# A change to a kernel

A Trainium2 kernel in raw Bass. Each change is traced through the code before it is run; then its result is given, and at the end why.

## The inputs

From the reference program:

~~~python
D_MODEL = 2048
BATCH = 1
SEQ = 512
DEPTH = 1
DEC_BATCH = 8
DEC_SEQ = 1
PAST_LEN = 2048
PAGE_SIZE = 128
HEAD_DIM = 128
N_HEADS = D_MODEL // HEAD_DIM
N_KV_HEADS = 4
KV_GROUP = N_HEADS // N_KV_HEADS
ATT_WIDTH = N_HEADS * HEAD_DIM
KV_WIDTH = N_KV_HEADS * HEAD_DIM
IDX_HEADS = 16
IDX_DIM = 128
IDX_SCALE = (IDX_HEADS * IDX_DIM) ** -0.5
TOPK_MAX = 256
Q_BLOCK = 128
POOL_WINDOWS = (2, 4, 8, 16)
POOL_GROUPS = 4
POOL_WIDTH = D_MODEL // 2
POOL_GROUP_DIM = POOL_WIDTH // POOL_GROUPS
POOL_STATE = max(POOL_WINDOWS) - 1
ROPE_THETA = 10000.0
EPS = 1e-6
IN_SIZES = (ATT_WIDTH, KV_WIDTH, KV_WIDTH, IDX_HEADS * IDX_DIM, IDX_DIM, IDX_HEADS,
            ATT_WIDTH, POOL_WIDTH, POOL_WIDTH, D_MODEL, D_MODEL)
IN_WIDTH = sum(IN_SIZES)
kernel_name = 'dsa_pool_gated_hybrid_step'
_drawn_inputs = setup_inputs
def setup_inputs(seed: int = 0) -> dict:
    key = jax.random.key(seed)
    ks = jax.random.split(key, 20)
    f = jnp.float32
    n_pages = PAST_LEN // PAGE_SIZE
    n_used = DEC_BATCH * n_pages
    n_pool = n_used + max(n_used // 4, 1)
    def nrm(k, shape, s):
        return jax.random.normal(k, shape, f) * s
    page_table = jax.random.permutation(ks[8], n_pool)[:n_used].reshape(DEC_BATCH, n_pages).astype(jnp.int32)
    return {
        'x_prompt': nrm(ks[0], (BATCH, SEQ, D_MODEL), 1.0),
        'x_sample': nrm(ks[1], (DEC_BATCH, DEC_SEQ, D_MODEL), 1.0),
        'c_prompt': nrm(ks[2], (BATCH, D_MODEL), 1.0),
        'c_sample': nrm(ks[3], (DEC_BATCH, D_MODEL), 1.0),
        'cache_k': nrm(ks[4], (DEPTH, n_pool, PAGE_SIZE, N_KV_HEADS, HEAD_DIM), 1.0),
        'cache_v': nrm(ks[5], (DEPTH, n_pool, PAGE_SIZE, N_KV_HEADS, HEAD_DIM), 1.0),
        'cache_kidx': nrm(ks[6], (DEPTH, n_pool, PAGE_SIZE, IDX_DIM), 1.0),
        'state_pool': nrm(ks[7], (DEPTH, DEC_BATCH, POOL_STATE, POOL_WIDTH), 1.0),
        'page_table': page_table,
        'g_norm': 1.0 + nrm(ks[9], (DEPTH, D_MODEL), 0.01),
        'w_ada': nrm(ks[10], (DEPTH, D_MODEL, 3 * D_MODEL), 0.5 * D_MODEL ** -0.5),
        'b_ada': nrm(ks[11], (DEPTH, 3 * D_MODEL), 0.01),
        'w_in': nrm(ks[12], (DEPTH, D_MODEL, IN_WIDTH), D_MODEL ** -0.5),
        'w_pool': nrm(ks[13], (DEPTH, POOL_GROUPS, POOL_GROUP_DIM, POOL_GROUP_DIM), POOL_GROUP_DIM ** -0.5),
        's_pool': 1.0 + nrm(ks[14], (DEPTH, POOL_WIDTH), 0.1),
        'w_a_proj': nrm(ks[15], (DEPTH, ATT_WIDTH, D_MODEL), ATT_WIDTH ** -0.5),
        'w_b_proj': nrm(ks[16], (DEPTH, POOL_WIDTH, D_MODEL), POOL_WIDTH ** -0.5),
        'w_out': nrm(ks[17], (DEPTH, D_MODEL, D_MODEL), D_MODEL ** -0.5),
        'g_final': 1.0 + nrm(ks[18], (D_MODEL,), 0.01),
    }
def setup_inputs(seed=0):
    import zlib
    import numpy as np
    out = dict(_drawn_inputs(seed))
    spreads = {}
    factors = {'g_norm': 5.916, 'b_ada': 4.969, 'g_final': 5.658}
    for name, (base, spread) in spreads.items():
        noise = np.random.default_rng([zlib.crc32(name.encode()), seed]).standard_normal(out[name].shape)
        drawn = base * np.exp(spread * noise) if base else spread * noise
        out[name] = __import__('jax').numpy.asarray(drawn.astype(out[name].dtype))
    for name, factor in factors.items():
        out[name] = (out[name] * factor).astype(out[name].dtype)
    return out
~~~

## The kernel

This version passes the check below. Parts that the changes do not touch are left out, as marked.

~~~python
from contextlib import ExitStack
import numpy as np
import concourse.bass as bass
import concourse.mybir as mybir
F32 = mybir.dt.float32
F32R = mybir.dt.float32r
BF16 = mybir.dt.bfloat16
U32 = mybir.dt.uint32
I32 = mybir.dt.int32
ALU = mybir.AluOpType
ACT = mybir.ActivationFunctionType
AX = mybir.AxisListType
P = 128
D = 2048
KT = D // P
SEQ = 512
NB = 8
TOK = SEQ + NB
HALF = TOK // 2
HEADS = 16
KVH = 4
# ... lines 22 to 29 left out
ATT_SCALE = P ** -0.5
IDX_SCALE = (HEADS * P) ** -0.5
MASKED = -1e30
TAKEN = -3e38
# ... lines 34 to 45 stand in the diff
S_AT = [(0, 0), (1, 0), (0, 128), (2, 0)]
PT_AT = {(qb, kb): sum(4 - k for k in range(kb)) + qb - kb for kb in range(4) for qb in range(kb, 4)}
class Chain:
    def __init__(self, eng, sem):
        self.eng, self.sem, self.base, self.k, self.per = eng, sem, 0, 0, None
    def count(self, ins):
        ins.then_inc(self.sem, 1)
        self.k += 1
    def step(self, ins):
        self.count(ins)
        self.eng.wait_ge(self.sem, self.at + self.k)
    at = 0
    def enter(self, i, first, per):
        self.base += self.k
        self.at = self.base + (i - first) * per
# ... lines 61 to 64 left out
        self.at, self.k = self.base, 0
ROW_GROUPS = (slice(0, 5, 4), slice(1, 2, 1), slice(2, 3, 1), slice(3, 4, 1))
def build(nc, t, out):
    ctx = ExitStack()
    sem_of = {}
    def sem(name):
        if name not in sem_of:
            sem_of[name] = ctx.enter_context(nc.semaphore(name))
        return sem_of[name]
    BASE = 16512
    def at(name, off, shape, dt=F32):
        size = int(np.prod(shape[1:])) * (2 if dt == BF16 else 4)
        assert off + size <= 229368 - BASE, (name, off, size)
        return nc.alloc_sbuf_tensor_at(name, shape, dt, offset=BASE + off)
# ... lines 79 to 84 left out
    A0 = 115712
# ... lines 86 to 92 stand in the diff
    xs = at("xs", A1, [NB, D])
    scoreS = at("scoreS", A1, [NB, PAST + 8])
    ys = at("ys", A1, [NB, D])
# ... lines 96 to 106 stand in the diff
    rows_cs = at("rows_cs", TAIL + 1664, [P, P])
    rows_cp = at("rows_cp", TAIL + 2176, [16, P])
    rows_b = at("rows_b", TAIL + 2688, [48, P])
    rows_gs = at("rows_gs", TAIL + 3200, [24, P])
# ... lines 111 to 116 left out
    qiT = [at(f"qiT{p}", A3 + 24672 + 2080 * p, [P, TOK]) for p in range(2)]
# ... lines 118 to 144 left out
    big1 = at("big1", A2, [P, KT, TOK])
    big2 = at("big2", A2 + 33280, [P, KT, TOK])
# ... lines 147 to 156 left out
    Z = A2 + 66560
# ... lines 158 to 162 left out
    ptf = at("ptf", TAIL + 2816, [NB, PAGES])
    pti = at("pti", TAIL + 2880, [NB, PAGES], I32)
    ksel = at("ksel", Z + 5216, [P, 2, 512])
# ... lines 166 to 176 stand in the diff
    gate_s = at("gate_s", A2 + 41472, [NB, D])
    gfin = at("gfin", A2 + 49664, [P, D])
    xch = at("xch", A2 + 57856, [P, 4, 512])
    sq_dump = at("sq_dump", Z + 8192, [P, 512])
    ssq = at("ssq", Z + 10240, [P, 5, 4])
# ... lines 182 to 187 left out
    mxq = misc[:, 88:92]
    nmq = misc[:, 92:96]
    sumq = misc[:, 96:100]
    rq = misc[:, 100:104]
    wiq = misc[:, 104:152]
    rcnt = misc[:, 152:216]
    own8 = misc[:, 216:224]
    wiD = misc[:, 224:232]
    sel8 = misc[0:16, 414:478]
    cT = misc[:, 240:384].rearrange("p (t b) -> p t b", b=9)
    newton = misc[:, 384:392]
# ... lines 199 to 204 stand in the diff
    ps = ctx.enter_context(nc.psum_tensor("ps", [P, 4, 512], F32))
    accv = [a[:, :, 0:HALF] for a in acc]
    modT = [acc[g % 2][:, 1, 128:200].rearrange("p (m t b) -> p m t b", m=2, b=9) for g in range(4)]
    xsT = acc[0][:, 1, 0:128].rearrange("p (t b) -> p t b", b=NB)
# ... lines 209 to 215 stand in the diff
    acc_free = [sem(f"acc_free{p}") for p in range(2)]
    S = sem
    w_in, w_ada, w_a, w_b, w_out = (t[n][0] for n in ("w_in", "w_ada", "w_a_proj", "w_b_proj", "w_out"))
    def cols(w, c):
        return w[:, bass.ds(c, P)].rearrange("(k p) n -> p k n", p=P)
    def quarter(w, kq, c):
        return w[kq * 512:(kq + 1) * 512, bass.ds(c, 512)].rearrange("(k p) n -> p k n", p=P)
    def halves(ap):
        return ap.rearrange("p (a n) -> p a n", a=2)
    block = ctx.enter_context(nc.Block())
    @block.sync
    def _(sp):
        def load(q, p, src, first=False):
            if not first:
                sp.wait_ge(lo_ready[p], q)
            k, n = src.shape[1], src.shape[2]
            dst = raw[p][:, 0:k * n].rearrange("p (k n) -> p k n", n=n)
            sp.dma_start(dst, src).then_inc(raw_landed[p], 16)
        def load_ada(u):
            if RING_USE[u]:
# ... lines 236 to 242 stand in the diff
                         (ident[:], t["k_ident"]),
                         (rows_b[:], t["b_ada"].rearrange("b (t p) -> (b t) p", p=P)),
                         (rows_gs[0:16, :], t["g_norm"].rearrange("b (t p) -> (b t) p", p=P)),
# ... lines 246 to 259 stand in the diff
            if u == ADA_UNITS - 4:
                sp.wait_ge(S("ring_done"), RING_LAST[0] + 1)
                load(Q_A, 0, cols(w_in, C_WI), first=True)
            if u == 1:
                sp.dma_start(xs[:], t["x_sample"].rearrange("b s d -> (b s) d")).then_inc(S("xs_landed"), 16)
# ... lines 265 to 273 stand in the diff
        sp.dma_start(cosT[:], t["k_cos"]).then_inc(S("rope_landed"), 16)
        sp.dma_start(sinT[:], t["k_sin"]).then_inc(S("rope_landed"), 16)
        with sp.Fori(0, 8) as i:
# ... lines 277 to 321 left out
        load(Q_F1, 1, cols(w_in, C_MA + P))
        with sp.Fori(1, 8) as i:
            load(Q_F1 + i, 0, cols(w_in, C_MA + 256 * i))
# ... lines 325 to 345 stand in the diff
                     ).then_inc(S("g_landed"), 16)
# ... lines 347 to 361 left out
    def _(pool):
# ... lines 363 to 367 left out
        pool.wait_ge(S("ring_done"), RING_LAST[4] + 1)
# ... lines 369 to 440 left out
    def _(act):
        def hi(q, p, first=False, n=2048):
            act.wait_ge(raw_landed[p], 16 * (q + 1))
            if not first:
                act.wait_ge(unit_done[p], q)
            nc.scalar.copy(whi[p][:, 0:n], raw[p][:, 0:n]).then_inc(hi_ready[p], 1)
        def root(n, c, summed, count):
# ... lines 448 to 454 stand in the diff
            act.wait_ge(S(f"x_landed{i}") if i < 4 else S("xs_landed"), 16)
            done = 0 if i == 4 else i + 1
            if done:
                act.wait_ge(S("ss_ready"), done)
            nc.scalar.activation(square_dump[0:n, :], x, ACT.Square, accum_out=ss[0:n, i:i + 1]
                                 ).then_inc(S("ss_ready"), 1)
            if i == 4:
                act.wait_ge(S("eps_ready"), 1)
            root(n, slice(i, i + 1), S("ss_ready"), done + 1)
        def x_columns(i):
            act.wait_ge(S("xT_done"), i + 1)
            for j in range(2):
                last = nc.scalar.copy(H[:, 4 * j:4 * j + 4, i * P:(i + 1) * P],
                                      ps[:, j, :].rearrange("p (k n) -> p k n", n=P))
# ... lines 469 to 477 stand in the diff
                nc.scalar.copy(act_hi[:, k, :], H[:, k, :]).then_inc(S("act_hi_ready"), 1)
# ... lines 479 to 500 stand in the diff
        def relu_scores(h, first=False):
# ... lines 502 to 512 left out
        relu_scores(0, first=True)
# ... lines 514 to 543 left out
        def body_c(h, first=False):
# ... lines 545 to 555 left out
            for b in range(4):
                bank, c = S_AT[b]
                w = (b + 1) * P
                last = nc.scalar.activation(prob[:, OFF[b]:OFF[b] + w], ps[:, bank, c:c + w], ACT.Exp,
                                            bias=nmq[:, b:b + 1], scale=ATT_SCALE, accum_out=sumq[:, b:b + 1])
# ... lines 561 to 565 left out
        body_c(0, first=True)
# ... lines 567 to 572 left out
        for g in range(4):
# ... lines 574 to 579 left out
            for j in range(2):
                act.wait_ge(unit_done[j], q + 2)
                if g or j:
                    act.wait_ge(S("pg_ready"), 2 * g + j)
                nc.scalar.activation(halves(e_back[:]), accv[j], ACT.Exp, scale=-1.0).then_inc(S("egb_ready"), 1)
                hi(q + 2, j)
                act.wait_ge(S("pg_ready"), 2 * g + j + 1)
                nc.scalar.copy(pool_hi[:, 2 * g + j, :], s_back[:]).then_inc(S("pool_hi_ready"), 1)
        act.wait_ge(S("pg_ready"), 8)
        def merge_b(j, first=False, n=1024):
# ... lines 590 to 593 left out
            nc.scalar.activation(halves(e_back[:]), accv[0], ACT.Exp, scale=-1.0).then_inc(acc_free[0], 1)
            hi(q + 1, 1, n=n)
        merge_b(0, first=True)
        with act.Fori(1, KT - 1) as j:
            merge_b(j)
# ... lines 599 to 605 stand in the diff
            for hf in range(2):
                act.dma_start(dst[:, hf, :], new[b:b + 1, :].broadcast_to([P, 512])).then_inc(landed, 16)
        for n in range(2 * (Q_F2 - Q_F1) + 1):
            if n == 3:
                act.wait_ge(S("out_front"), 6 * 16)
# ... lines 611 to 618 stand in the diff
                for k in range(8):
                    att_high(k)
            if n:
# ... lines 622 to 625 left out
                nc.scalar.activation(halves(e_back[:]), accv[p], ACT.Exp, scale=-1.0).then_inc(acc_free[p], 1)
            if 0 <= n - 5 < NB:
                act.wait_ge(S("sa_T"), n - 4)
                nc.scalar.copy(kselT[:, 0:2, :].rearrange("p a n -> p (a n)"), ps[:, 0, :]).then_inc(S("sa_ka"), 1)
                if n - 4 < NB:
                    new_rows(ksel, out["k_s"], n - 4, S("ksel_new"))
                if n > 5:
                    act.wait_ge(S("sa_pv"), n - 5)
# ... lines 634 to 640 left out
        act.wait_ge(unit_done[1], Q_G)
# ... lines 642 to 647 left out
        nc.scalar.copy(sm[:, :, 0:NB], big2[:, :, SEQ:TOK]).then_inc(S("sm_hi_ready"), 1)
        def out_squares(c, first=False, final=False):
# ... lines 650 to 654 left out
            for n, i in enumerate(order):
# ... lines 656 to 663 left out
                nc.scalar.activation(sq_dump[0:parts, :], src, ACT.Square,
                                     accum_out=ssq[0:parts, i, bass.ds(c, 1)]).then_inc(S("ssy_ready"), 1)
                if final and i:
                    norm_group(n - 1)
        def norm_group(g):
            rows = ROW_GROUPS[g]
            root(P, rows, S("ssy_sum"), g + 1)
            act.wait_ge(S("rstd_ready"), g + 1)
# ... lines 672 to 678 stand in the diff
        out_squares(3, final=True)
    @block.vector
    def _(dve):
        v = nc.vector
        chain = Chain(dve, sem("dve_chain"))
        step = chain.step
        def inverse_root(n, c, count):
            var, root, tmp = ss[0:n, c], rstd[0:n, c], newton[0:n, c]
            dve.wait_ge(S("root_ready"), count)
            step(v.tensor_scalar(var, var, 1.0 / D, EPS, ALU.mult, ALU.add))
            step(v.reciprocal(root, root))
            step(v.tensor_tensor(tmp, root, root, ALU.mult))
            step(v.tensor_tensor(tmp, tmp, var, ALU.mult))
# ... lines 692 to 699 stand in the diff
        step(last)
        pg = pgf[:].rearrange("p n b -> p (n b)")
        step(v.scalar_tensor_tensor(pg, pg, 32.0, lane.broadcast_to([P, 4 * NB]), ALU.mult, ALU.add))
        v.tensor_copy(pgr[:], pg).then_inc(S("pgr_ready"), 1)
        dve.wait_ge(S("rows_T"), 1)
# ... lines 705 to 711 stand in the diff
            step(inverse_root(P, slice(i, i + 1), i + 2))
            v.tensor_scalar(x_tok[:, i, :], x_tok[:, i, :], rstd[:, i:i + 1], None, ALU.mult
                            ).then_inc(S("xhat_ready"), 1)
        def x_columns(i):
            dve.wait_ge(S("xT_done"), i + 1)
            for j in range(2, 4):
# ... lines 718 to 735 stand in the diff
        dve.wait_ge(S("xT_dve"), 4)
# ... lines 737 to 740 left out
        def modulate(g):
# ... lines 742 to 744 left out
            dve.wait_ge(S("mod_T"), 2 * g + 2)
# ... lines 746 to 767 left out
        def rope(q, p, fills, dst, ready, ready_n):
# ... lines 769 to 773 left out
            dve.wait_ge(acc_free[p], fills + 1)
            v.tensor_tensor(dst, dst, swp[:], ALU.add).then_inc(ready, 1)
            dve.wait_ge(ready, ready_n)
        dve.wait_ge(unit_done[0], Q_A + 1)
        v.tensor_scalar(halves(wiT[:]), accv[0][0:HEADS], IDX_SCALE, None, ALU.mult).then_inc(acc_free[0], 1)
# ... lines 779 to 784 left out
        def add_scores(h, first=False):
# ... lines 786 to 793 left out
        def index_query(i, p, first=False):
            h = 2 * i + p
            if not first:
# ... lines 797 to 803 stand in the diff
        v.tensor_tensor(wiD, ps[:, 3, 48:56], own8, ALU.mult).then_inc(S("wiD_ready"), 1)
# ... lines 805 to 807 left out
        index_query(0, 1, first=True)
        add_scores(0, first=True)
# ... lines 810 to 868 left out
        def body_c(h, first=False):
            q = Q_C + h
# ... lines 871 to 877 stand in the diff
                pt_copy(h)
            step(v.max_index(idx8[:], max8[0:NB], a))
            chain.count(v.tensor_copy(idxS[:, bass.ds(8 * h, 8)], idx8[:]))
# ... lines 881 to 886 left out
            v.tensor_tensor(halves(silu_ga[:, h, :]), accv[1], halves(ebuf[:]), ALU.mult).then_inc(acc_free[1], 1)
            dve.wait_ge(acc_free[1], N_C + h + 1)
            v.tensor_copy(sgaS[:, h, :], silu_ga[:, h, SEQ:TOK]).then_inc(S("sga_ready"), 1)
# ... lines 890 to 896 left out
            v.tensor_scalar(nmq, mxq, -ATT_SCALE, None, ALU.mult).then_inc(S("nm_ready"), 1)
# ... lines 898 to 904 left out
        body_c(0, first=True)
# ... lines 906 to 968 left out
        with dve.Fori(0, KT) as j:
# ... lines 970 to 979 left out
            dve.wait_ge(unit_done[1], Q_E + j + 1)
            v.tensor_tensor(halves(big2[:, j, :]), accv[1], halves(s_back[:]), ALU.mult).then_inc(acc_free[1], 1)
# ... lines 982 to 996 left out
        def att_low(k):
            dve.wait_ge(S("att_hi_ready"), k + 1)
            v.tensor_tensor(act_lo[:, k, 0:SEQ], att_stage[k % STAGES][:], act_hi[:, k, 0:SEQ].bitcast(F32), ALU.subtract)
            v.tensor_tensor(act_lo[:, k, SEQ:TOK], attS[:, k, :], act_hi[:, k, SEQ:TOK].bitcast(F32), ALU.subtract
                            ).then_inc(S("att_split"), 1)
        for n in range(2 * (Q_F2 - Q_F1) + 1):
# ... lines 1003 to 1014 stand in the diff
            if n:
                i, p = (n - 1) // 2, (n - 1) % 2
                dve.wait_ge(acc_free[p], N_F1 + i + 1)
                step(v.tensor_scalar(e_back[:], e_back[:], 1.0, None, ALU.add))
                v.reciprocal(big1[:, n - 1, :], e_back[:]).then_inc(S("sma_ready"), 1)
# ... lines 1020 to 1024 left out
                v.tensor_copy(r[5], r[3]).then_inc(S("rowf_ready"), 1)
# ... lines 1026 to 1052 stand in the diff
                            ).then_inc(S("m_split"), 1)
# ... lines 1054 to 1061 stand in the diff
            v.tensor_tensor(y, ps[:, i, :], gate_p[:, bass.ds(512 * c, 512)], ALU.mult).then_inc(S("y_free"), 1)
            dve.wait_ge(S("y_free"), 4 * c + i + 1)
            v.tensor_tensor(y, y, xch[:, i, :], ALU.add).then_inc(S("y_added"), 1)
        def sample_halves(c, done, count):
            dve.wait_ge(done, count)
            v.tensor_copy(srow[:], acc[0][0:16, 0, :]).then_inc(S("srow_ready"), 1)
        def sample_rows(c):
# ... lines 1069 to 1071 left out
            v.tensor_tensor(y, y, srow[0:NB, :], ALU.add).then_inc(S("ys_added"), 1)
# ... lines 1073 to 1118 left out
    def _(pe):
        mm = nc.tensor.matmul
        def tile(q, p, fills, kt=KT, hi_=act_hi, lo_=act_lo, parts=None, free=True, between=None,
                 early=None):
            if free:
                pe.wait_ge(acc_free[p], fills)
            if early is None:
                pe.wait_ge(lo_ready[p], q + 1)
            else:
                pe.wait_ge(S("lo_early"), early)
            for k in range(kt):
                if early is not None and k == 8:
                    pe.wait_ge(lo_ready[p], q + 1)
                if parts is not None:
                    pe.wait_ge(parts, k + 1)
                wh, wl = whi[p][:, k * P:(k + 1) * P], wlo[p][:, k * P:(k + 1) * P]
                for n, (w, x) in enumerate(((wh, hi_), (wh, lo_), (wl, hi_))):
                    for a in range(2):
                        last = mm(acc[p][:, a, 0:HALF], w, x[:, k, a * HALF:(a + 1) * HALF],
                                  start=(k == 0 and n == 0), stop=(k == kt - 1 and n == 2))
                if k == kt - 1:
                    last.then_inc(unit_done[p], 1)
                if between is not None and k % 4 == 3:
# ... lines 1142 to 1182 stand in the diff
                if i:
                    pe.wait_ge(S("xT_act"), i)
                    pe.wait_ge(S("xT_dve"), i)
# ... lines 1186 to 1192 stand in the diff
        def score(h, p):
# ... lines 1194 to 1255 left out
        for j in range(8):
            if j >= 6:
                pe.wait_ge(S("kv_ready"), j - 1)
            tile(Q_B + j // 2, j % 2, N_B + j // 2, free=j < 6,
                 between=(lambda s: chunk_stages(4 * j - 4 + s)) if j else None)
# ... lines 1261 to 1264 left out
        tile(Q_C, 0, N_C, between=lambda s: chunk_stages(CHUNKS - 4 + s))
# ... lines 1266 to 1275 left out
        for kv in range(KVH):
            tr(ps[0:NB, 0, kv * P:(kv + 1) * P], kT[:, kv, SEQ:TOK], ident[:])
        for kv in range(KVH):
# ... lines 1279 to 1364 left out
        def keys_T(b):
            pe.wait_ge(S("ksel_landed"), 32 * (b + 1))
            for kv in range(KVH):
                for hf in range(2):
                    last = tr(ps[:, kv // 2, (kv % 2) * 256 + hf * P:(kv % 2) * 256 + (hf + 1) * P],
                              ksel[:, hf, kv * P:(kv + 1) * P], ident[:])
            last.then_inc(S("sa_T"), 1)
        def sample_logits(b):
# ... lines 1373 to 1398 stand in the diff
            if part == 1 and 0 <= n - 6 < NB:
                sample_prob_T(n - 6)
            if part == 2 and 0 <= n - 6 < NB:
# ... lines 1402 to 1416 stand in the diff
        def out_chunk(c, first=False, final=False):
# ... lines 1418 to 1423 left out
            for kq, i in products:
# ... lines 1425 to 1427 left out
                if kq == 0:
# ... lines 1429 to 1432 left out
                    elif i in (0, 4):
                        pe.wait_ge(acc_free[0], N_G)
                        pe.wait_ge(S("attS_ready"), NB)
# ... lines 1436 to 1459 left out
        out_chunk(0, first=True)
# ... lines 1461 to 1471 left out
def shape_constants():
# ... lines 1473 to 1480 left out
    return {
        "k_cos": np.concatenate([cos, cos]), "k_sin": np.concatenate([sin, -sin]),
        "k_ident": np.eye(P, dtype=np.float32), "k_sel": sel,
# ... lines 1484 to 1489 stand in the diff
def kernel(**inputs):
# ... lines 1491 to 1501 left out
~~~

## The check

Each version is built for the chip and then run in the instruction-level simulator with its race detector on. The run must end, and the outputs must be finite and agree with the reference within bounds. A version can fail by a data race, a semaphore race, a deadlock, NaN or inf, wrong values, a read of memory that it has not written, or a refusal by the build. The simulator fills memory that was never written with NaN and refuses most reads of bytes that still belong to an earlier tile. The race detector takes semaphore waits and drains, with what follows from them, as order. Queue order serves between TensorE's matmuls and transposes, except in the row-tile case below; on another engine it does not order a compute instruction's write after an earlier compute instruction's read, whatever the distance. It also counts as data races, when nothing orders them, two engines on one PSUM bank and 32-partition quadrant, reads included; two matmuls from different row tiles of one tiling mode into one bank and quadrant; and two Pool instructions in which different Q7 cores both read or both write the same 16 partitions, the cores being counted from each operand's start partition. A wait on an engine's compute instruction covers its earlier compute instructions. Most reads of SBUF or PSUM bytes last written under another tensor's name are refused, padding included.

## Change 1, to the kernel above

~~~diff
--- before.py
+++ after.py
@@ -34,12 +34,14 @@
 C_Q, C_K, C_V, C_QI, C_KI, C_WI = 0, 2048, 2560, 3072, 5120, 5248
 C_GA, C_U, C_GB, C_MA, C_MB = 5264, 7312, 8336, 9360, 11408
 CHUNKS = 4 * NB
-ADA_CHUNKS = [8, 9, 10, 11, 4, 0, 5, 1, 6, 2, 7, 3]
+ADA_CHUNKS = [4, 0, 5, 1, 6, 2, 7, 3]
 RING = 6
 ADA_UNITS = 4 * len(ADA_CHUNKS)
 RING_AT = [u % RING if u < ADA_UNITS - 6 else (1, 3, 5)[u % 3] for u in range(ADA_UNITS)]
 RING_USE = [RING_AT[:u].count(RING_AT[u]) for u in range(ADA_UNITS)]
 RING_LAST = [max(u for u in range(ADA_UNITS) if RING_AT[u] == i) for i in range(RING)]
+STAGES = 8
+STAGE_ADA = [RING_AT.count(i) for i in range(STAGES)]
 Q_A, Q_B, Q_C, Q_D, Q_E, Q_F1, Q_F2, Q_G, Q_END = 0, 9, 13, 29, 37, 53, 61, 69, 77
 N_A, N_B, N_C, N_D, N_E, N_F1, N_F2, N_G = 0, 9, 11, 27, 35, 51, 59, 67
 OFF = [0, 128, 384, 768, 1280]
@@ -86,7 +88,7 @@
     ident = at("ident", A0, [P, P])
     identb = at("identb", A0 + 512, [P, P], BF16)
     misc = at("misc", A0 + 768, [P, 512])
-    qSm = at("qSm", A0 + 2816, [P, NB, KVH, HEADS])
+    qSm = at("qSm", A0 + 2816, [P, 528])
     sgaS = at("sgaS", A0 + 5376, [P, HEADS, NB])
     attS = at("attS", A0 + 5888, [P, HEADS, NB])
     A1 = A0 + 6400
@@ -96,11 +98,10 @@
     A2 = A1 + 8256
     TAIL = A2 + 78336
     ring = [at(f"ring{i}", 66560 + 8192 * i, [P, 2048]) for i in range(RING)]
-    gate_bias = at("gate_bias", 1024, [NB + 1, D])
-    gate_rows = at("gate_rows", 9216, [NB + 1, D])
     x_tok = at("x_tok", A2 + 8192, [P, 4, D])
     H = at("H", A2 + 40960, [P, KT, TOK])
-    modb = [at(f"modb{c}", A2 + 74240 + 2048 * c, [NB + 1, 512]) for c in range(2)]
+    modb = [at(f"modb{c}", A2 + 74240 + 2048 * c, [P, 512]) for c in range(2)]
+    cWide = at("cWide", A2, [P, KT, 32])
     mA = at("mA", TAIL, [P, KT, 9])
     mB = at("mB", TAIL + 576, [P, KT, 9])
     tri = at("tri", TAIL + 1152, [P, P])
@@ -166,11 +167,15 @@
     vsel = at("vsel", Z + 9312, [P, 2, 512])
     rowf = at("rowf", A1, [NB, 6, 256])
     kselT = at("kselT", A1, [P, KVH, 256])
-    pS = at("pS", A1 + 4096, [HEADS, 256])
-    pST = at("pST", A1 + 5120, [P, 2, HEADS])
-    STAGES = 8
+    pS = at("pS", A1 + 4096, [P, 256])
+    pST = at("pST", A1 + 5120, [P, 64])
+    oS = at("oS", A1 + 5376, [P, P])
     att_stage = [at(f"att_stage{s}", Z + 5216 + 2048 * s if s < 4 else A1 + 2048 * (s - 4), [P, SEQ])
                  for s in range(STAGES)]
+    gate_wide = at("gate_wide", Z, [P, KT, 32])
+    gate_part = at("gate_part", Z + 2048, [P, 512])
+    gate_unit = [at("gate_unit0", Z + 5216, [P, 2048]), at("gate_unit1", A1, [P, 2048])]
+    gate_row = at("gate_row", TAIL + 1664, [NB + 1, 512])
     yrow = at("yrow", A2, [P, 4, D])
     sm = at("sm", Z, [P, KT, P], F32R)
     gate_p = at("gate_p", A2 + 33280, [P, D])
@@ -199,6 +204,7 @@
     max8 = misc[:, 392:400]
     eps = misc[:, 400:401]
     lane = misc[:, 403:404]
+    sum4 = misc[:, 404:413]
     qiS_rows = qiS[:].rearrange("p (r x) -> p r x", x=144)[:, :, 0:P].rearrange("p r (j c) -> p r j c", c=32)
     vS = misc[:, 480:512].rearrange("p (k b) -> p k b", b=NB)
     acc = [ctx.enter_context(nc.psum_tensor(f"acc{p}", [P, 2, 512], F32)) for p in range(2)]
@@ -209,7 +215,7 @@
     att_dram = nc.dram_tensor("att_dram", (HEADS, P, SEQ), F32).ap()
     gate_dram = nc.dram_tensor("gate_dram", (NB + 1, D), F32).ap()
     raw_landed = [sem(f"raw_landed{p}") for p in range(2)]
-    ring_landed = [sem(f"ring_landed{i}") for i in range(RING)]
+    stage_landed = [sem(f"stage_landed{i}") for i in range(STAGES)]
     hi_ready = [sem(f"hi_ready{p}") for p in range(2)]
     lo_ready = [sem(f"lo_ready{p}") for p in range(2)]
     unit_done = [sem(f"unit_done{p}") for p in range(2)]
@@ -236,7 +242,7 @@
                 former = max(v for v in range(u) if RING_AT[v] == RING_AT[u])
                 sp.wait_ge(S("ring_done"), former + 1)
             sp.dma_start(ring[RING_AT[u]][:].rearrange("p (k n) -> p k n", n=512),
-                         quarter(w_ada, u % 4, 512 * ADA_CHUNKS[u // 4])).then_inc(ring_landed[RING_AT[u]], 16)
+                         quarter(w_ada, u % 4, 512 * ADA_CHUNKS[u // 4])).then_inc(stage_landed[RING_AT[u]], 16)
         for n, (dst, src) in enumerate((
                          (rows_cs[:], t["c_sample"].rearrange("b (t p) -> (b t) p", p=P)),
                          (rows_cp[:], t["c_prompt"].rearrange("b (t p) -> (b t) p", p=P)),
@@ -246,14 +252,12 @@
                          (rows_gs[16:24, :], t["s_pool"].rearrange("b (t p) -> (b t) p", p=P)),
                          (sel8, t["k_sel"]),
                          (rcnt, t["k_rcnt"]), (tri[:], t["k_tri"]), (lane, t["k_lane"]),
-                         (own8, t["k_own"]))):
+                         (own8, t["k_own"]), (sum4, t["k_sum4"]))):
             sp.dma_start(dst, src).then_inc(S("tables_landed"), 16)
             if n == 2:
                 load_ada(0)
         sp.dma_start(pgi[:], t["page_table"].rearrange("(o b) n -> o b n", o=1).broadcast_to([P, NB, PAGES])
                      ).then_inc(S("pages_landed"), 16)
-        sp.dma_start(gate_bias[:], t["b_ada"][0:1, 2 * D:3 * D].broadcast_to([NB + 1, D])
-                     ).then_inc(S("gate_bias_landed"), 16)
         for u in range(ADA_UNITS):
             if u >= 1:
                 load_ada(u)
@@ -265,9 +269,6 @@
             if 2 <= u < 6:
                 i = u - 2
                 sp.dma_start(x_tok[:, i, :], t["x_prompt"][0, i * P:(i + 1) * P, :]).then_inc(S(f"x_landed{i}"), 16)
-            if u == 24:
-                sp.wait_ge(S("gate_rows_ready"), 4)
-                sp.dma_start(gate_dram, gate_rows[:]).then_inc(S("gate_stored"), 16)
         sp.wait_ge(S("ring_done"), RING_LAST[1] + 1)
         load(Q_A, 1, cols(w_in, C_KI), first=True)
         sp.wait_ge(S("xT_act"), 4)
@@ -325,21 +326,44 @@
             load(Q_F1 + i, 1, cols(w_in, C_MA + 256 * i + P))
         load(Q_F2, 0, cols(w_a, 0))
         load(Q_F2, 1, cols(w_a, P))
-        sp.wait_ge(S("sa_pv"), NB)
+        sp.wait_ge(S("sa_oT"), NB)
         for k in range(KT):
             if k >= STAGES:
                 sp.wait_ge(S("att_split"), k - STAGES + 1)
-            sp.dma_start(att_stage[k % STAGES][:], att_dram[k]).then_inc(S(f"att_landed{k % STAGES}"), 16)
-        with sp.Fori(1, 8) as i:
-            load(Q_F2 + i, 0, cols(w_a, 256 * i))
-            load(Q_F2 + i, 1, cols(w_a, 256 * i + P))
-        sp.wait_ge(S("att_split"), KT)
-        sp.dma_start(ys[:], t["x_sample"].rearrange("b s d -> (b s) d")).then_inc(S("xs2_landed"), 16)
+            sp.dma_start(att_stage[k % STAGES][:], att_dram[k]).then_inc(stage_landed[k % STAGES], 16)
+        def load_gate_bias(c):
+            if c:
+                sp.wait_ge(S("gate_stored"), 16 * c)
+            sp.dma_start(gate_row[:], t["b_ada"][0:1, 2 * D + 512 * c:2 * D + 512 * (c + 1)].broadcast_to([NB + 1, 512])
+                         ).then_inc(S("gate_bias_landed"), 16)
+        def load_gate_unit(u):
+            if u >= 2:
+                sp.wait_ge(S("gate_used"), u - 1)
+            sp.dma_start(gate_unit[u % 2][:].rearrange("p (k n) -> p k n", n=512),
+                         quarter(w_ada, u % 4, 2 * D + 512 * (u // 4))).then_inc(S(f"gate_landed{u % 2}"), 16)
+        for n in range(2, 2 * 8):
+            load(Q_F2 + n // 2, n % 2, cols(w_a, P * n))
+            if n == 4:
+                sp.wait_ge(S("att_split"), KT)
+                load_gate_bias(0)
+            c, part = divmod(n - 4, 3)
+            if n >= 4 and part < 2:
+                load_gate_unit(4 * c + 2 * part)
+                load_gate_unit(4 * c + 2 * part + 1)
+            if n >= 7 and part == 0:
+                sp.wait_ge(S("gate_row_ready"), c)
+                sp.dma_start(gate_dram[:, 512 * (c - 1):512 * c], gate_row[:]).then_inc(S("gate_stored"), 16)
+                load_gate_bias(c)
         for kq in range(2):
             load(Q_G, kq, quarter(w_out, kq, 0))
+        sp.wait_ge(S("gate_used"), 16)
+        sp.dma_start(ys[:], t["x_sample"].rearrange("b s d -> (b s) d")).then_inc(S("g_landed"), 16)
+        sp.wait_ge(S("gate_row_ready"), 4)
+        sp.dma_start(gate_dram[:, 512 * 3:512 * 4], gate_row[:]).then_inc(S("gate_stored"), 16)
         for kq in range(2, 4):
             load(Q_G + 1, kq - 2, quarter(w_out, kq, 0))
         sp.wait_ge(S("sm_ready"), 1)
+        sp.wait_ge(S("gate_stored"), 4 * 16)
         sp.dma_start(gate_p[:], gate_dram[0:1, :].broadcast_to([P, D])).then_inc(S("g_landed"), 16)
         sp.dma_start(gate_s[:], gate_dram[1:NB + 1, :]).then_inc(S("g_landed"), 16)
         sp.dma_start(gfin[:], t["g_final"].rearrange("(o d) -> o d", o=1).broadcast_to([P, D])
@@ -448,7 +472,7 @@
             act.wait_ge(summed, count)
             nc.scalar.activation(rstd[0:n, c], ss[0:n, c], ACT.Sqrt, bias=eps[0:n, :],
                                  scale=1.0 / D).then_inc(S("root_ready"), 1)
-        act.wait_ge(S("tables_landed"), 11 * 16)
+        act.wait_ge(S("tables_landed"), 12 * 16)
         nc.scalar.copy(identb[:], ident[:]).then_inc(S("identb_ready"), 1)
         def squares(i):
             n, x = (P, x_tok[:, i, :]) if i < 4 else (NB, xs[:])
@@ -469,9 +493,9 @@
             last.then_inc(S("xT_act"), 1)
         def mod_rows(c):
             act.wait_ge(S("ring_done"), 4 * (c + 1))
-            if c >= 6:
-                act.wait_ge(S("mod_T"), c - 5)
-            nc.scalar.copy(modb[c % 2][:], acc[c % 2][0:NB + 1, 0, :]).then_inc(S("mod_rows"), 1)
+            if c >= 2:
+                act.wait_ge(S("mod_T"), c - 1)
+            nc.scalar.copy(modb[c % 2][:], acc[c % 2][:, 0, :]).then_inc(S("mod_rows"), 1)
         def act_high(g):
             for k in range(4 * g, 4 * g + 4):
                 act.wait_ge(S("H_ready"), k + 1)
@@ -479,22 +503,25 @@
         squares(4)
         squares(0)
         squares(1)
+        mod_rows(0)
+        squares(2)
+        mod_rows(1)
         x_columns(0)
-        squares(2)
+        squares(3)
+        mod_rows(2)
         x_columns(1)
-        squares(3)
+        mod_rows(3)
         x_columns(2)
         mod_rows(4)
         x_columns(3)
+        act_high(0)
         mod_rows(5)
-        act.wait_ge(S("gate_stored"), 16)
-        for g in range(1, 4):
-            mod_rows(4 + 2 * g)
-            if g == 3:
-                act.wait_ge(S("ring_done"), RING_LAST[2] + 1)
-                hi(Q_A, 0, first=True)
-            mod_rows(5 + 2 * g)
-            act_high(g - 1)
+        act_high(1)
+        mod_rows(6)
+        act.wait_ge(S("ring_done"), RING_LAST[2] + 1)
+        hi(Q_A, 0, first=True)
+        mod_rows(7)
+        act_high(2)
         act.wait_ge(S("ring_done"), RING_LAST[3] + 1)
         hi(Q_A, 1, first=True)
         act_high(3)
@@ -599,7 +626,7 @@
         merge_b(KT - 1, n=2048)
         act.wait_ge(S("smb_ready"), KT)
         def att_high(k):
-            act.wait_ge(S(f"att_landed{k % STAGES}"), 16 * (k // STAGES + 1))
+            act.wait_ge(stage_landed[k % STAGES], 16 * (STAGE_ADA[k % STAGES] + k // STAGES + 1))
             nc.scalar.copy(act_hi[:, k, 0:SEQ], att_stage[k % STAGES][:])
             nc.scalar.copy(act_hi[:, k, SEQ:TOK], attS[:, k, :]).then_inc(S("att_hi_ready"), 1)
         def new_rows(dst, new, b, landed):
@@ -611,8 +638,8 @@
                 new_rows(ksel, out["k_s"], 0, S("ksel_new"))
             if 0 <= n - 6 < NB:
                 act.wait_ge(S("sa_nm"), n - 5)
-                nc.scalar.activation(pS[:], ps[0:HEADS, 2, 0:256], ACT.Exp, bias=nmq[0:HEADS, 0:1], scale=ATT_SCALE,
-                                     accum_out=sumq[0:HEADS, 0:1]).then_inc(S("sa_exp"), 1)
+                nc.scalar.activation(pS[:], ps[:, 2, 0:256], ACT.Exp, bias=nmq[:, 0:1], scale=ATT_SCALE,
+                                     accum_out=sumq[:, 0:1]).then_inc(S("sa_exp"), 1)
             if n == 2 * (Q_F2 - Q_F1):
                 act.wait_ge(unit_done[1], Q_F2)
                 act.wait_ge(S("attS_ready"), NB)
@@ -672,7 +699,7 @@
             for i in range(rows.start, rows.stop, rows.step):
                 y, parts = (yrow[:, i, 0:1024], P) if i < 4 else (ys[:, 0:1024], NB)
                 nc.scalar.activation(y, y, ACT.Copy, scale=rstd[0:parts, i:i + 1]).then_inc(S("y_scaled"), 1)
-        act.wait_ge(S("ssq_zero"), 1)
+        act.wait_ge(S("sm_zero"), 2)
         out_squares(0, first=True)
         with act.Fori(1, 3) as c:
             out_squares(c)
@@ -692,8 +719,9 @@
             step(v.tensor_scalar(tmp, tmp, -0.5, 1.5, ALU.mult, ALU.add))
             return v.tensor_tensor(root, root, tmp, ALU.mult)
         v.memset(eps, EPS).then_inc(S("eps_ready"), 1)
+        step(v.memset(cWide[:], 0.0))
         dve.wait_ge(S("pages_landed"), 16)
-        dve.wait_ge(S("tables_landed"), 11 * 16)
+        dve.wait_ge(S("tables_landed"), 12 * 16)
         for i in range(4):
             g = slice(32 * i, 32 * i + 32)
             last = v.tensor_copy(pgf[g], pgi[g, :, i::4].rearrange("p b n -> p n b"))
@@ -705,7 +733,8 @@
         v.tensor_copy(cT[:, :, 1:9], ps[:, 0, 0:128].rearrange("p (b t) -> p t b", b=NB))
         v.tensor_copy(bT, ps[:, 1, 16:64])
         v.tensor_copy(misc[:, 48:72], ps[:, 1, 64:88])
-        v.tensor_copy(cT[:, :, 0], ps[:, 1, 0:16]).then_inc(S("cT_ready"), 1)
+        step(v.tensor_copy(cT[:, :, 0], ps[:, 1, 0:16]))
+        v.tensor_copy(cWide[:, :, 0:NB + 1], cT).then_inc(S("cT_ready"), 1)
         step(inverse_root(NB, slice(4, 5), 1))
         v.tensor_scalar(xs[:], xs[:], rstd[0:NB, 4:5], None, ALU.mult).then_inc(S("xs_ready"), 1)
         def x_hat(i):
@@ -718,18 +747,11 @@
                 last = v.tensor_copy(H[:, 4 * j:4 * j + 4, i * P:(i + 1) * P],
                                      ps[:, j, :].rearrange("p (k n) -> p k n", n=P))
             last.then_inc(S("xT_dve"), 1)
-        def gate_row(c):
-            dve.wait_ge(S("ring_done"), 4 * (c + 1))
-            v.tensor_tensor(gate_rows[:, 512 * c:512 * (c + 1)], acc[c % 2][0:NB + 1, 0, :],
-                            gate_bias[:, 512 * c:512 * (c + 1)], ALU.add).then_inc(S("gate_rows_ready"), 1)
-        dve.wait_ge(S("gate_bias_landed"), 16)
         x_hat(0)
-        gate_row(0)
         dve.wait_ge(S("xs_T"), 1)
         step(v.tensor_copy(H[:, :, SEQ:TOK], xsT))
         for i in range(1, 4):
             x_hat(i)
-            gate_row(i)
             x_columns(i - 1)
         x_columns(3)
         dve.wait_ge(S("xT_act"), 4)
@@ -797,7 +819,7 @@
                 dve.wait_ge(S("idx_mm"), h - 1)
             rope(Q_A + 1 + i, p, N_A + 1 + i, qiT[p][:], S("qi_ready"), h + 1)
             v.tensor_copy(qiS_rows[:, :, :, bass.ds(h, 1)],
-                          qiT[p][:, SEQ:TOK].rearrange("p (r j) -> p r j", j=4).unsqueeze(3)).then_inc(S("qiS_done"), 1)
+                          qiT[p][:, SEQ:TOK].rearrange("p (r j) -> p r j", j=4).unsqueeze(3))
         index_query(0, 0, first=True)
         dve.wait_ge(S("ki_T"), 1)
         v.tensor_copy(wiq, ps[:, 3, 0:48])
@@ -871,7 +893,7 @@
             rope(q, 0, N_C + h, qT[:], S("q_ready"), h + 1)
             kv = h // 4
             a = scoreS[:, 0:PAST + 1]
-            chain.count(v.tensor_copy(qSm[:].rearrange("p b k h -> p b (k h)")[:, :, bass.ds(kv * HEADS + h, 1)],
+            chain.count(v.tensor_copy(qSm[:, 0:512].rearrange("p (b x) -> p b x", x=64)[:, :, bass.ds(kv * 12 + h, 1)],
                                       qT[:, SEQ:TOK].unsqueeze(2)))
             step(v.max(max8[0:NB], a))
             if not first:
@@ -1003,12 +1025,11 @@
             if 0 <= n - 6 < NB:
                 b = n - 6
                 dve.wait_ge(S("sa_qk"), b + 1)
-                step(v.reduce_max(mxq[0:HEADS, 0:1], ps[0:HEADS, 2, 0:256], AX.X))
-                v.tensor_scalar(nmq[0:HEADS, 0:1], mxq[0:HEADS, 0:1], -ATT_SCALE, None, ALU.mult
-                                ).then_inc(S("sa_nm"), 1)
+                step(v.reduce_max(mxq[:, 0:1], ps[:, 2, 0:256], AX.X))
+                v.tensor_scalar(nmq[:, 0:1], mxq[:, 0:1], -ATT_SCALE, None, ALU.mult).then_inc(S("sa_nm"), 1)
                 dve.wait_ge(S("sa_exp"), b + 1)
-                step(v.reciprocal(rq[0:HEADS, 0:1], sumq[0:HEADS, 0:1]))
-                v.tensor_scalar(pS[:], pS[:], rq[0:HEADS, 0:1], None, ALU.mult).then_inc(S("sa_prob"), 1)
+                step(v.reciprocal(rq[:, 0:1], sumq[:, 0:1]))
+                v.tensor_scalar(pS[:], pS[:], rq[:, 0:1], None, ALU.mult).then_inc(S("sa_prob"), 1)
             if n == 2 * (Q_F2 - Q_F1):
                 for k in range(KT):
                     att_low(k)
@@ -1026,27 +1047,43 @@
             if n == 4:
                 dve.wait_ge(S("rowf_T"), 1)
                 v.tensor_copy(rowT[:].rearrange("p a b -> p (a b)"), ps[:, 3, 0:2 * NB]).then_inc(S("rows_ready"), 1)
+                step(v.memset(pST[:], 0.0))
             if 0 <= n - 6 < NB:
                 dve.wait_ge(S("sa_pT"), b + 1)
-                v.tensor_copy(pST[:].rearrange("p a h -> p (a h)"), ps[:, 2, 256:256 + 2 * HEADS]
-                              ).then_inc(S("sa_pst"), 1)
+                v.tensor_copy(pST[:, 0:32].rearrange("p (k g) -> p k g", g=4),
+                              ps[:, 2, 256:512].rearrange("p (k x) -> p k x", x=32)[:, :, 0:4]).then_inc(S("sa_pst"), 1)
                 dve.wait_ge(S("sa_pv"), b + 1)
-                v.tensor_tensor(attS[:, :, b], ps[:, 3, 64:64 + HEADS], sgaS[:, :, b], ALU.mult
-                                ).then_inc(S("attS_ready"), 1)
+                v.tensor_copy(oS[:], ps[:, 3, 64:192]).then_inc(S("sa_o"), 1)
             if 0 <= n - 5 < NB:
                 dve.wait_ge(S("sa_T"), n - 4)
                 v.tensor_copy(kselT[:, 2:4, :].rearrange("p a n -> p (a n)"), ps[:, 1, :]).then_inc(S("sa_kd"), 1)
+            if 0 <= n - 6 < NB:
+                dve.wait_ge(S("sa_oT"), b + 1)
+                v.tensor_tensor(attS[:, :, b].rearrange("p (k g) -> p k g", g=4),
+                                ps[:, 3, 256:384].rearrange("p (k x) -> p k x", x=32)[:, :, 0:4],
+                                sgaS[:, :, b].rearrange("p (k g) -> p k g", g=4), ALU.mult).then_inc(S("attS_ready"), 1)
         dve.wait_ge(S("att_split"), KT)
         dve.wait_ge(S("sma_ready"), KT)
+        step(v.memset(gate_wide[:], 0.0))
+        v.tensor_copy(gate_wide[:, :, 0:NB + 1], cT).then_inc(S("gate_wide_ready"), 1)
+        for j in range(KT):
+            i, p = j // 2, j % 2
+            dve.wait_ge(unit_done[p], Q_F2 + i + 1)
+            v.tensor_tensor(halves(big1[:, j, :]), accv[p], halves(big1[:, j, :]), ALU.mult).then_inc(acc_free[p], 1)
+            dve.wait_ge(acc_free[p], N_F2 + i + 1)
+            v.tensor_tensor(big2[:, j, :], big1[:, j, :], big2[:, j, :], ALU.add).then_inc(S("m_ready"), 1)
+            c, part = divmod(j - 3, 3)
+            if j >= 3 and part == 1 and c < 4:
+                dve.wait_ge(S("gate_used"), 4 * c + 4)
+                if c:
+                    dve.wait_ge(S("gate_summed"), c)
+                v.tensor_copy(gate_part[:], ps[:, 0, :]).then_inc(S("gate_part_ready"), 1)
+            if j >= 3 and part == 2 and c < 4:
+                dve.wait_ge(S("gate_summed"), c + 1)
+                dve.wait_ge(S("gate_bias_landed"), 16 * (c + 1))
+                v.tensor_tensor(gate_row[:], ps[0:NB + 1, 1, :], gate_row[:], ALU.add).then_inc(S("gate_row_ready"), 1)
         v.memset(sm[:].bitcast(F32), 0.0).then_inc(S("sm_zero"), 1)
-        v.memset(ssq[:], 0.0).then_inc(S("ssq_zero"), 1)
-        with dve.Fori(0, 8) as i:
-            for p in range(2):
-                j = 2 * i + p
-                dve.wait_ge(unit_done[p], Q_F2 + i + 1)
-                v.tensor_tensor(halves(big1[:, j, :]), accv[p], halves(big1[:, j, :]), ALU.mult).then_inc(acc_free[p], 1)
-                dve.wait_ge(acc_free[p], N_F2 + i + 1)
-                v.tensor_tensor(big2[:, j, :], big1[:, j, :], big2[:, j, :], ALU.add).then_inc(S("m_ready"), 1)
+        v.memset(ssq[:], 0.0).then_inc(S("sm_zero"), 1)
         for k in range(KT):
             dve.wait_ge(S("m_hi_ready"), k + 1)
             v.tensor_tensor(act_lo[:, k, :], big2[:, k, :], act_hi[:, k, :].bitcast(F32), ALU.subtract
@@ -1054,8 +1091,7 @@
         dve.wait_ge(S("sm_hi_ready"), 1)
         v.tensor_tensor(sm[:, :, NB:2 * NB], big2[:, :, SEQ:TOK], sm[:, :, 0:NB].bitcast(F32), ALU.subtract
                         ).then_inc(S("sm_ready"), 1)
-        dve.wait_ge(S("g_landed"), 48)
-        dve.wait_ge(S("xs2_landed"), 16)
+        dve.wait_ge(S("g_landed"), 64)
         def out_rows(c, i, done, count):
             dve.wait_ge(done, count)
             y = yrow[:, i, bass.ds(512 * c, 512)]
@@ -1142,41 +1178,36 @@
                     between(k // 4)
         def cond_chunk(c):
             for u in range(4 * c, 4 * c + 4):
-                pe.wait_ge(ring_landed[RING_AT[u]], 16 * (RING_USE[u] + 1))
+                pe.wait_ge(stage_landed[RING_AT[u]], 16 * (RING_USE[u] + 1))
                 for k in range(4):
-                    last = mm(acc[c % 2][0:NB + 1, 0, :], cT[:, 4 * (u % 4) + k, :],
+                    last = mm(acc[c % 2][32 * k:32 * k + 32, 0, :], cWide[:, 4 * (u % 4) + k, :],
                               ring[RING_AT[u]][:, k * 512:(k + 1) * 512],
-                              start=(u % 4 == 0 and k == 0), stop=(u % 4 == 3 and k == 3))
+                              start=(u % 4 == 0), stop=(u % 4 == 3))
                 last.then_inc(S("ring_done"), 1)
         tr = nc.tensor.transpose
-        pe.wait_ge(S("tables_landed"), 11 * 16)
+        pe.wait_ge(S("tables_landed"), 12 * 16)
         tr(ps[:, 0, 0:128], rows_cs[:], ident[:])
         tr(ps[:, 1, 0:16], rows_cp[:], ident[0:16, 0:16])
         tr(ps[:, 1, 16:64], rows_b[:], ident[0:48, 0:48])
         tr(ps[:, 1, 64:88], rows_gs[:], ident[0:24, 0:24]).then_inc(S("rows_T"), 1)
         pe.wait_ge(S("cT_ready"), 1)
         def mod_columns(c):
-            pe.wait_ge(S("mod_rows"), c - 3)
+            pe.wait_ge(S("mod_rows"), c + 1)
             part, g = divmod(ADA_CHUNKS[c], 4)
             if g >= 2:
                 pe.wait_ge(S("H_ready"), 4 * g - 7)
             for m in range(4):
-                last = tr(modT[g][:, part, m, :], modb[c % 2][:, m * P:(m + 1) * P],
-                          ident[0:NB + 1, 0:NB + 1])
+                last = mm(modT[g][:, part, m, :], modb[c % 2][:, m * P:(m + 1) * P], sum4, start=True, stop=True)
             last.then_inc(S("mod_T"), 1)
         for n in range(len(ADA_CHUNKS)):
-            if 2 <= n < 6:
-                pe.wait_ge(S("gate_rows_ready"), n - 1)
-            elif n >= 6:
-                pe.wait_ge(S("mod_rows"), n - 5)
+            if n >= 2:
+                pe.wait_ge(S("mod_rows"), n - 1)
             cond_chunk(n)
             if n == 0:
                 pe.wait_ge(S("xs_ready"), 1)
                 for k in range(KT):
                     last = tr(xsT[:, k, :], xs[:, k * P:(k + 1) * P], ident[0:NB, 0:NB])
                 last.then_inc(S("xs_T"), 1)
-            if n >= 5:
-                mod_columns(n - 1)
             if n in (1, 2, 3, 4):
                 i = n - 1
                 pe.wait_ge(S("xhat_ready"), i + 1)
@@ -1186,7 +1217,9 @@
                 for k in range(KT):
                     last = tr(ps[:, k // 4, (k % 4) * P:(k % 4 + 1) * P], x_tok[:, i, k * P:(k + 1) * P], ident[:])
                 last.then_inc(S("xT_done"), 1)
-        mod_columns(11)
+            if n:
+                mod_columns(n - 1)
+        mod_columns(7)
         pe.wait_ge(S("H_ready"), 9)
         tile(Q_A, 0, N_A, parts=S("act_lo_ready"), free=False)
         tile(Q_A, 1, N_A, free=False)
@@ -1373,26 +1406,30 @@
             pe.wait_ge(S("sa_ka"), b + 1)
             pe.wait_ge(S("sa_kd"), b + 1)
             for kv in range(KVH):
-                last = mm(ps[0:HEADS, 2, 0:256], qSm[:, b, kv, :], kselT[:, kv, :], start=(kv == 0), stop=(kv == 3))
+                last = mm(ps[32 * kv:32 * kv + 32, 2, 0:256], qSm[:, 64 * b + 16 * kv:64 * b + 16 * kv + 32],
+                          kselT[:, kv, :], start=True, stop=True)
             last.then_inc(S("sa_qk"), 1)
         def sample_prob_T(b):
             pe.wait_ge(S("sa_prob"), b + 1)
             for hf in range(2):
-                last = tr(ps[:, 2, 256 + hf * HEADS:256 + (hf + 1) * HEADS], pS[:, hf * P:(hf + 1) * P],
-                          ident[0:HEADS, 0:HEADS])
+                last = tr(ps[:, 2, 256 + hf * P:256 + (hf + 1) * P], pS[:, hf * P:(hf + 1) * P], ident[:])
             last.then_inc(S("sa_pT"), 1)
         def sample_values(b):
             pe.wait_ge(S("sa_pst"), b + 1)
             pe.wait_ge(S("vsel_landed"), 32 * (b + 1))
             if b:
+                pe.wait_ge(S("sa_o"), b)
                 pe.wait_ge(S("attS_ready"), b)
             else:
                 pe.wait_ge(S("rows_ready"), 1)
-            for kv in range(KVH):
-                for hf in range(2):
-                    last = mm(ps[:, 3, 64 + 4 * kv:68 + 4 * kv], vsel[:, hf, kv * P:(kv + 1) * P],
-                              pST[:, hf, 4 * kv:4 * kv + 4], start=(hf == 0), stop=(hf == 1))
+            for hf in range(2):
+                for kv in range(KVH):
+                    last = mm(ps[32 * kv:32 * kv + 32, 3, 64:192], pST[:, 16 * hf + 4 * kv:16 * hf + 4 * kv + 32],
+                              vsel[:, hf, kv * P:(kv + 1) * P], start=(hf == 0), stop=(hf == 1))
             last.then_inc(S("sa_pv"), 1)
+        def sample_columns(b):
+            pe.wait_ge(S("sa_o"), b + 1)
+            tr(ps[:, 3, 256:384], oS[:], ident[:]).then_inc(S("sa_oT"), 1)
         def sample_steps(n, part):
             if part == 0 and n == 4:
                 row_numbers()
@@ -1402,15 +1439,38 @@
                 sample_values(n - 6)
             if part == 2 and 0 <= n - 5 < NB:
                 keys_T(n - 5)
+            if part == 3 and 0 <= n - 6 < NB:
+                sample_columns(n - 6)
             if part == 3 and 0 <= n - 5 < NB:
                 sample_logits(n - 5)
         for n in range(2 * (Q_F2 - Q_F1)):
             tile(Q_F1 + n // 2, n % 2, N_F1 + n // 2, between=lambda part: sample_steps(n, part))
+        def gate_product(u):
+            pe.wait_ge(S(f"gate_landed{u % 2}"), 16 * (u // 2 + 1))
+            if u == 0:
+                pe.wait_ge(S("gate_wide_ready"), 1)
+            elif u % 4 == 0:
+                pe.wait_ge(S("gate_part_ready"), u // 4)
+            for k in range(4):
+                last = mm(ps[32 * k:32 * k + 32, 0, :], gate_wide[:, 4 * (u % 4) + k, :],
+                          gate_unit[u % 2][:, k * 512:(k + 1) * 512], start=(u % 4 == 0), stop=(u % 4 == 3))
+            last.then_inc(S("gate_used"), 1)
+        def gate_sum(c):
+            pe.wait_ge(S("gate_part_ready"), c + 1)
+            if c:
+                pe.wait_ge(S("gate_row_ready"), c)
+            mm(ps[0:NB + 1, 1, :], sum4, gate_part[:], start=True, stop=True).then_inc(S("gate_summed"), 1)
+        def gate_steps(n, quarter_done):
+            c, part = divmod(n - 3, 3)
+            if n < 3 or c >= 4:
+                return
+            if part < 2 and quarter_done in (1, 3):
+                gate_product(4 * c + 2 * part + quarter_done // 2)
+            if part == 2 and quarter_done == 1:
+                gate_sum(c)
         tile(Q_F2, 0, N_F2, parts=S("att_split"))
-        tile(Q_F2, 1, N_F2)
-        with pe.Fori(1, 8) as i:
-            tile(Q_F2 + i, 0, N_F2 + i)
-            tile(Q_F2 + i, 1, N_F2 + i)
+        for n in range(1, 2 * 8):
+            tile(Q_F2 + n // 2, n % 2, N_F2 + n // 2, between=lambda part: gate_steps(n, part))
         def sample_sum(c):
             pe.wait_ge(S("srow_ready"), c + 1)
             mm(acc[0][0:64, 1, :], sel8, srow[:], start=True, stop=True).then_inc(S("srow_mm"), 1)
@@ -1484,6 +1544,7 @@
         "k_rcnt": np.ascontiguousarray(np.broadcast_to((1.0 / cnt).astype(np.float32).reshape(1, 64), (P, 64))),
         "k_own": np.array([[float(r // 32 == b % 4 and r % 32 // 16 == b // 4) for b in range(NB)] for r in range(P)],
                           np.float32),
+        "k_sum4": np.array([[float(r % 32 == b) for b in range(NB + 1)] for r in range(P)], np.float32),
         "k_lane": (np.arange(P) % 32).astype(np.float32).reshape(P, 1),
         "k_tri": np.where(np.arange(P)[None, :] > np.arange(P)[:, None], np.float32(MASKED), np.float32(0.0)),
     }
~~~

### Trace

1. The hunks in order.
- ADA_CHUNKS drops the four gate chunks (12 to 8). ADA_UNITS becomes 32. STAGES moves up and STAGE_ADA is new.
- qSm becomes [P, 528].
- gate_bias and gate_rows go. modb becomes 128 rows. cWide is placed at A2.
- pS, pST, oS, gate_wide, gate_part, gate_unit and gate_row are placed or resized.
- sum4 takes misc columns 404:413. ring_landed becomes stage_landed.
- SP loads k_sum4 as table 12, drops the early gate store, and loads gate units among the w_a units.
- ACT: waits of 12*16, a new mod_rows order, and 128-row sample softmax.
- DVE: cWide memset and fill, gate_row removed, 128-row sample softmax, the oS copy, and an unrolled F2 loop with gate sums.
- PE: cond_chunk writes four column tiles, mod_columns multiplies by sum4 and starts at n=1, sample products are per quadrant, and gate steps are added.
- k_sum4 is a new constant.

2. Is cond_chunk legal and right? `mm(acc[c % 2][32 * k:32 * k + 32, 0, :], cWide[...])` gives M=32, K=128 and N=512 fp32, which is one bank. The starts are 0, 32, 64 and 96. For each k the first write is u%4==0 with start set. The Trainium skill's PSUM page puts the zero region at bank times written quadrants, so four groups in four quadrants do not clear each other. cWide is zeroed in full under `step`, then columns 0:9 are filled before cT_ready. All 128 rows of acc are therefore defined. Whether a tensor in the left-out lines overlaps A2..A2+2048 cannot be seen.

3. Is the sum over quadrants right? `mm(modT[g][:, part, m, :], modb[c % 2][:, m * P:(m + 1) * P], sum4)` has K=128, M=128, N=9. sum4[r, b] is 1 where r%32==b, so the output is the sum of the four partial rows for b. The shape [128, 9] matches the 9 columns of modT. sum4 ends at 413, below sel8 at 414, and above lane at 403. The values are correct.

4. Reuse of modb and acc bank 0: cond_chunk(2) waits mod_rows ≥ 1, so ACT has read acc[0] bank 0. mod_rows(2) waits mod_T ≥ 1, so PE has read modb[0]. PE issues mod_columns(0) at n=1, before that is needed. At c=7 the waits are mod_rows ≥ 8 in mod_columns and mod_T ≥ 6 in mod_rows. No cycle appears here.

5. Which banks does the moved mod_columns write, and who else is in them? ADA_CHUNKS[0] = 4, so divmod gives part 1, g 0. modT[0] is `acc[0][:, 1, 128:200]`, which is bank 1 of acc[0] on all 128 partitions. `xsT = acc[0][:, 1, 0:128]` lies in the same bank. The old code first called mod_columns at n=5. The new code calls mod_columns(0) at n=1.

6. PE by hand. n=0: cond_chunk(0), wait xs_ready ≥ 1, sixteen transposes into xsT, xs_T becomes 1. n=1: there is no mod_rows wait, because that needs n ≥ 2. cond_chunk(1) waits only on stage_landed. Then i=0: `pe.wait_ge(S("xhat_ready"), i + 1)` waits for 1, and `if i:` skips xT_act and xT_dve. The transposes go to ps. Then mod_columns(0) waits mod_rows ≥ 1. Since g=0 it has no H_ready wait, and it writes acc[0] bank 1.

7. DVE by hand: `x_hat(0)` raises xhat_ready to 1. Only afterwards come `dve.wait_ge(S("xs_T"), 1)` and `step(v.tensor_copy(H[:, :, SEQ:TOK], xsT))`. The wait on xhat_ready ≥ 1 covers DVE work before that copy, not the copy. The copy's only increment is dve_chain, on which PE does not wait here.

8. Does mod_rows ≥ 1 carry the order through ACT? ACT runs squares(4), squares(0), squares(1), mod_rows(0). These wait on tables_landed, xs_landed, x_landed0 and 1, ss_ready (raised by ACT's own squares), eps_ready (raised at the DVE start) and ring_done ≥ 4. None follows the xsT copy. Does SP carry it? The loads behind chunks 0 and 1 are units 0 to 7. Units 6 and 7 wait on ring_done, which PE raises. The x loads have no DVE wait. So no path leads from the copy to mod_columns(0).

9. The columns differ (0:128 against 128:200), but the PSUM page of the Trainium skill says that TensorE writing and VectorE reading one bank and quadrant collide whatever the columns. The check counts this as a data race. The next call, mod_columns(1) at n=2, comes after `pe.wait_ge(S("xT_dve"), 1)`, which follows the xsT copy in DVE's work, so only the first call is exposed.

10. Sample attention: column 64b+16kv+g in qSm equals kv*12+h with h=4kv+g. For b=7, kv=3 the slice is 496:528, inside the tensor. The zero fill of qSm is in left-out lines. The four logits products write all 128 rows of ps bank 2. pST columns reach 16+12+32=60 of 64, zeroed at n=4 after rowf_T. `sample_values` has hf outer, with start at hf=0 per quadrant. PE reads oS after sa_o, and DVE overwrites it only after sa_oT, through its own earlier wait. These places close.

11. Late gate: the gate_unit buffers lie over att_stage and load after att_split ≥ 16. Unit u waits gate_used ≥ u-1. gate_product(4c) waits gate_part_ready ≥ c, so ps bank 0 has been read. gate_sum(c) waits gate_row_ready ≥ c, so bank 1 has been read. gate_row is reloaded after gate_stored ≥ 16c. g_landed counts four DMAs, and DVE waits for 64. With c=3, the products run at n=12 and 13 and the sum at n=14, while DVE handles them at j=13 and 14. No deadlock is visible.

12. Weighing: no build refusal shows in the printed lines, and the arithmetic holds. The fault met first is near the start: mod_columns(0) writes bank 1 of acc[0] while nothing orders DVE's read of xsT from that bank. The missing order exists on every schedule. The forecast is a data race reported as a PSUM bank conflict.

Verdict before the run: it fails with a data race (chance of passing: 8 in 100).

### Result

The version failed with a data race.

~~~text
PsumBankConflict: PSUM bank conflict (core 0): PE WRITE(acc0) and the earlier DVE READ(acc0) both use PSUM bank 1, partitions 0-31, and nothing orders them: the earlier instruction is DVE instruction #28 and engine PE is only synchronized with DVE instructions through #27.
Prior Instruction I-1980 : DVE TensorCopy wait:S[xs_T]>=1 out=[dt.float32@H_74_set+512:[[8320, 128], [520, 16], [1, 8]]] in=[dt.float32@acc0_set+512:[[1024, 128], [1, 128]]]  update:S[dve_chain]++1
Current Instruction I-3807 :  PE Matmult wait:S[mod_rows]>=1 out=[dt.float32@acc0_set+676:[[1024, 128], [1, 9]]] in=[dt.float32@misc_60_set+404:[[512, 128], [1, 9]], dt.float32@modb0_75_set:[[512, 128], [1, 128]]] start_tensor_calc=True stop_tensor_calc=True tile_size=(128, 128) tile_position=(0, 0) 
~~~

## Trying a fix

Steps 5 to 9 found this: PE's write at acc0_set+676 is mod_columns(0), and DVE #28 is the xsT copy, on which PE waits only through #27. A repair needs a wait that follows the copy; xhat_ready ≥ 2 does, since x_hat(1) comes after it.

~~~diff
--- before.py
+++ after.py
@@ -1219,4 +1219,5 @@
                 last.then_inc(S("xT_done"), 1)
             if n:
+                pe.wait_ge(S("xhat_ready"), 2)
                 mod_columns(n - 1)
         mod_columns(7)
~~~

The second xhat_ready increment comes after the xsT copy on DVE, so the wait covers the copy before the first modT write. No cycle appears: x_hat(1) needs the root from squares(1), which precedes mod_rows(0) on ACT, and xs_T, raised at n=0. Later calls already meet the count. The remaining risk is a later fault in sample attention or the gate products, where left-out lines decide the address overlaps. Chance of passing: 77 in 100.

The patched version passed the check.

The run confirms that `xhat_ready` ≥ 2 orders the xsT copy before `mod_columns(0)`, and that no second fault appears in the check; the patched version was not run on a chip. The patch cures the fault. It adds one order that the fault does not need: `mod_columns(0)` now also waits for `x_hat(1)`, which it does not read, so these two cannot overlap. No part of the change is lost.

## Why change 1 failed

The check counts two engines on one PSUM bank and quadrant, with nothing ordering them, as a data race, whatever the columns. In the kernel before the change `mod_columns` first ran at n=5, after PE's `xT_dve` waits, which `x_columns` satisfies after the copy. By the PSUM page of the Trainium skill an overlap in time on the chip raises `PSUM_COLLISION` and can corrupt the read; whether the timing makes them overlap was not run.

The trace in hindsight. The forecast was right, and steps 5 to 9 decided it. Steps 2 and 10 left the bytes under cWide and the zero fill of qSm to left-out lines. The pass of the patched version settles both for the check, along with the gate counts of step 11. Step 9's claim that only the first call is exposed holds by the code: before `mod_columns(1)` PE already waits for `xT_dve` 1, which `x_columns(0)` raises after the copy. The pass does not test that claim, because the added wait at n=1 also comes before each later call.

To carry over. When an instruction that uses PSUM is moved, list every tensor in the bank and quadrants that it touches, and check that each access to them by another engine is ordered before or after it, directly or through a chain of waits. A wait orders an earlier access only if its count needs, directly or through a chain of waits, the increment of that access or of a later instruction on that engine; an increment by the instruction before the access does not cover it.
